# A change to a kernel

A Trainium2 kernel in raw Bass. Each change is traced through the code before it is run; then its result is given, and at the end why.

## The inputs

From the reference program:

~~~python
D_MODEL = 1024
BATCH = 1
SEQ = 512
DEPTH = 2
HEAD_DIM = 64
NSA_HEADS = 8
NSA_KV_HEADS = 2
NSA_GROUP = NSA_HEADS // NSA_KV_HEADS
SB_HEADS = 8
CMP_BLOCK = 32
CMP_STRIDE = 16
SLC_BLOCK = 64
SLC_TOPK = 16
WINDOW = 512
WIN_QBLOCK = 128
SLC_QCHUNK = 64
SB_QBLOCK = 128
D_FF = 2816
CONV_WIDTH = 3
ROPE_THETA = 10000.0
RMS_EPS = 1e-6
NEG_INF = -1e30
FORCE_BONUS = 1e4
NSA_WIDTH = NSA_HEADS * HEAD_DIM
KV_WIDTH = NSA_KV_HEADS * HEAD_DIM
SB_WIDTH = SB_HEADS * HEAD_DIM
IN_SPLITS = (NSA_WIDTH, 6 * KV_WIDTH, 3 * NSA_HEADS, 3 * SB_WIDTH, 2 * D_MODEL)
IN_WIDTH = sum(IN_SPLITS)
DEPTH_2 = 1
NA_HEADS = 8
NA_WIDTH = NA_HEADS * HEAD_DIM
NA_ROWS = 8
NA_COLS = 16
GRID_W = 64
DIL_PAIRS = ((128, 1), (512, 4), (2048, 16))
NB_GROUPS = len(DIL_PAIRS)
NB_HEADS_PER_GROUP = 4
NB_HEADS = NB_GROUPS * NB_HEADS_PER_GROUP
NB_WIDTH = NB_HEADS * HEAD_DIM
ALIBI_MAX_EXP = 8.0
LOCAL_QBLOCK = 64
N_IN = 3 * NA_WIDTH + 3 * NB_WIDTH + 2 * D_MODEL
NORM_EPS = 1e-6
def setup_inputs(seed=0):
    out = dict(first_inputs(seed))
    for name, value in second_inputs(seed + 1).items():
        if name != "x":
            out[name + "_2"] = value
    return out
def setup_inputs(seed=0):
    import zlib
    import numpy as np
    out = dict(_drawn_inputs(seed))
    spreads = {}
    factors = {'ck_pe': 28.492,
     'ck_b1': 48.519,
     'cv_pe': 4.859,
     'cv_b1': 7.888,
     'conv_b': 4.051,
     'g_post_ffn': 3.237,
     'ffn1_pre_g_2': 3.345,
     'ffn1_post_g_2': 4.931,
     'na_rpb_2': 2.773,
     'mix_post_g_2': 2.782,
     'ffn2_pre_g_2': 3.945,
     'ffn2_post_g_2': 5.8}
    for name, (base, spread) in spreads.items():
        noise = np.random.default_rng([zlib.crc32(name.encode()), seed]).standard_normal(out[name].shape)
        drawn = base * np.exp(spread * noise) if base else spread * noise
        out[name] = jnp.asarray(drawn.astype(out[name].dtype))
    for name, factor in factors.items():
        out[name] = (out[name] * factor).astype(out[name].dtype)
    return out
~~~

## The kernel

This version passes the check below. Parts that the changes do not touch are left out, as marked.

~~~python
import concourse.bass as bass
from concourse import mybir
from contextlib import ExitStack
import numpy as np
P = 128
T = 512
D = 1024
KT = D // P
TT = T // P
HD = 64
FF = 2816
FT = FF // P
# ... lines 13 to 29 left out
def _columns(parts):
    cols, at = {}, 0
# ... lines 32 to 42 left out
WIN = 2 * P
NA_KIND, NA_COL, NA_V = (0, 1, 1, 2), (0, 8, 24, 32), ((0, 1), (4, 5), (5, 6), (2, 3))
V_COL = (0, 16, 32, 48, 8, 24, 40)
BAND_KEY, BAND_V = (0, 64, 192, 256), ((0, 1), (4, 5), (5, 6), (2, 3))
# ... lines 47 to 61 left out
def shape_constants():
    c, c2 = np.zeros((P, CONST_N), np.float32), np.zeros((P, CONST2_N), np.float32)
    def put(name, a):
        to, (at, n) = (c, CONST_COLS[name]) if name in CONST_COLS else (c2, CONST2_COLS[name])
        to[:a.shape[0], at:at + n] = a
    r = np.arange(P)
    put("ident", np.eye(P))
    put("negtri", np.where(r[:, None] >= r[None, :], -1.0, 0.0))
# ... lines 70 to 94 left out
def build(nc, A, consts, consts2, toep, out):
# ... lines 96 to 99 left out
    ctx = ExitStack()
    with ctx:
        def sem(name):
            return ctx.enter_context(nc.semaphore(name))
# ... lines 104 to 110 stand in the diff
        strict_bf = keep("strict_bf", [P, P], bf16)
        zeros_bf = keep("zeros_bf", [P, P], bf16)
        sums = keep("sums", [P, CH, TT])
        halfsum = keep("halfsum", [P, TT])
        root1 = keep("root1", [P, TT])
        root2 = keep("root2", [P, TT])
        eps = keep("eps", [P, 1])
        warm = keep("warm", [P, 4])
        keep("gap_small", [P, 16])
        x = keep("x", [P, TT, D])
        raw = keep("raw", [P, 2, 2048])
        whi = keep("whi", [P, 2, 2048], f32r)
        with ExitStack() as same:
            wlo_sum = same.enter_context(nc.sbuf_tensor("wlo_sum", [P, 2, 2048], f32))
        wlo = keep("wlo", [P, 2, 2048], f32r)
        sq = keep("sq", [P, 2, T])
        acc = keep("acc", [P, T])
        tmp = keep("tmp", [P, 2, T])
        rs, tg, tu = sq, sq, tmp
        sE = (sq, tmp)
        def C(name):
# ... lines 132 to 137 stand in the diff
                self.stack.__enter__()
                return self
            def get(self, name, shape, dt=f32):
                return self.stack.enter_context(nc.sbuf_tensor(name, shape, dt))
            def __exit__(self, *a):
                self.stack.__exit__(*a)
        hh = keep("hh", [P, KT, T], f32r)
        with Region() as r:
            gp_d = r.get("gp_d", [P, D])
        hl = keep("hl", [P, KT, T], f32r)
        with Region() as r:
# ... lines 149 to 171 left out
            with Region() as q:
                onhi = q.get("onhi", [P, 4, T], f32r)
                onlo = q.get("onlo", [P, 4, T], f32r)
                with Region() as n:
                    nqT = n.get("nqT", [P, 4, T])
                    kT = n.get("kT", [P, 4, T])
                    nv = n.get("nv", [P, TT, 4 * HD])
                    cs = n.get("cs", [P, 32, NCMP])
                    kcT = n.get("kcT", [P, 2, NCMP])
                    vc = n.get("vc", [NCMP, 2, HD])
# ... lines 182 to 185 left out
                    with Region() as m:
                        kvA = m.get("kvA", [P, 2, T])
                        kvB = m.get("kvB", [P, 2, T])
                        w1 = m.get("w1", [P, 2, CMPL, HD])
                        w2 = m.get("w2", [P, HD])
                        hid = m.get("hid", [P, 2 * NCMP])
                    with Region() as m:
                        nP = m.get("nP", [P, 3, 2, T])
                        nPT = m.get("nPT", [P, 2, 2, T])
                        sv = m.get("sv", [P, TT, 8 * HD])
                        skT = m.get("skT", [P, 4, T])
                        sqT = m.get("sqT", [P, 4, T])
                oshi = q.get("oshi", [P, 4, T], f32r)
# ... lines 199 to 206 stand in the diff
                    yhi = n.get("yhi", [P, KT, T], f32r)
                    ylo = n.get("ylo", [P, KT, T], f32r)
                    ga = n.get("ga", [P, T])
                    gb = n.get("gb", [P, T])
# ... lines 211 to 213 left out
        with Region() as r:
# ... lines 215 to 217 left out
            with Region() as q:
# ... lines 219 to 225 left out
                wsum = [[q.get(f"wsum_{name}{j}", [P, 3, 512], f32r) for name in ("hi", "lo")] for j in range(2)]
# ... lines 227 to 236 left out
            with Region() as q:
                cst2 = q.get("cst2", [P, CONST2_N])
                tab = q.get("tab", [P, 8, 8, BAND])
                with Region() as n:
                    bqT = n.get("bqT", [P, 3, 2, T])
                    bkT = n.get("bkT", [P, 3, 2, T])
                    with Region() as m:
                        bv0 = m.get("bv0", [P, 7, 4 * HD])
                        bv = m.get("bv", [P, 2, TT, 4 * HD])
# ... lines 246 to 256 left out
                with Region() as n:
                    av = n.get("av", [P, 7, 8 * HD])
# ... lines 259 to 282 left out
        def C2(name):
            at, n = CONST2_COLS[name]
            return cst2[:, at:at + n]
        pair = [ctx.enter_context(nc.psum_tensor(f"pair{i}", [P, 2, 512], f32)) for i in range(4)]
        bank = [pair[i // 2][:, i % 2, :] for i in range(8)]
# ... lines 288 to 294 left out
        SEMS = {}
        for name in """const_in const_rest const2_in table_in pos_in gp_in gp1_in gq_in zeros_set toep_zero toep_filled
            tables_t tables_copied ang_ready sin_done tables_ready negones_set
            tok_done sq0_done sq1_done half_set root1_done root2_done x_ready xg_ready turned hh_ready h_ready
# ... lines 299 to 305 stand in the diff
            bqk_act bqk_dve dtab_set dil_scores dil_biased dil_exp dil_scaled dil_transposed dil_copied dil_pv ob_copied ln_done lse_ready lseT_done lseT_ready mx_ready aexp_done
            hs_copied hs_set hs_hi hs_ready ws_set ws_hi raw_lo prod_done s1_done s2_done c22_done c_done silu_done mul_done a2_hi
            alpha_ready alpha_b alpha_used ob_hi ob_ready out_st""".split():
            SEMS[name] = sem(name)
        S = type("Named", (), SEMS)
        NSA = [step for t in range(4) for step in [(t, None, None)] + [(t, b, i) for b in range(2) for i in range(TT)]]
        NSA_SCORES = [k for k, step in enumerate(NSA) if step[1] is not None]
# ... lines 313 to 318 stand in the diff
        DIL = [(0, t, i, (i,)) for t in range(2) for i in range(TT)] + [(g, t, 2 * u, (2 * u, 2 * u + 1)) for g in (1, 2) for t in range(2) for u in range(2)]
        ND, DIL_END = len(DIL), (4, 8, 10, 12, 14, 16)
        DIL_KIND = [(0, 0), (0, 1), (0, 2), (1, 0), (1, 1), (1, 2), (2, 2), (2, 0), (2, 1)]
        DIL_UNITS = [(DEPTH * VL + u // 2, u % 2) for u in range(34, 43)]
        NA_UNITS = [(DEPTH * VL + u // 2, u % 2) for u in range(43, 49)]
        def held(s0, i):
            return (2 * s0 + i) % 4
        def at_unit(v, s0, j):
            return v + (s0 + j) // 2, (s0 + j) % 2
        def spare(hi, lo):
            return [t.rearrange("p k c -> p (k c)") for t in (hi, lo)]
# ... lines 330 to 337 left out
        def quarters(u0, q):
            return (pair[u0 % 2], pair[1 - u0 % 2]) if q == 0 else (pair[2], pair[3])
# ... lines 340 to 351 left out
        def _(sp):
# ... lines 353 to 404 left out
            for l in range(DEPTH):
                for kv, name in enumerate(("ck", "cv")):
                    for d in range(2):
                        sp.dma_start(perows[:, 2 * l + kv, d * HD:(d + 1) * HD], A[name + "_pe"][l]).then_inc(S.table_in, 16)
                    sp.dma_start(cb1[kv * HD:(kv + 1) * HD, l:l + 1], A[name + "_b1"][l].rearrange("(p o) -> p o", o=1)).then_inc(S.table_in, 16)
# ... lines 410 to 414 left out
            for l in range(DEPTH):
# ... lines 416 to 425 left out
                for kv, name in enumerate(("ck", "cv")):
                    for d in range(2):
                        sp.dma_start(w1[d * HD:(d + 1) * HD, kv], A[name + "_w1"][l].rearrange("(p d) h -> d p h", d=HD)).then_inc(S.cmp_in, 16)
                    sp.dma_start(w2[kv * HD:(kv + 1) * HD, :], A[name + "_w2"][l]).then_inc(S.cmp_in, 16)
# ... lines 430 to 437 left out
                sp.wait_ge(S.so_lo, 4 * l + 4)
# ... lines 439 to 486 left out
        def _(pool):
            pool.memset(warm[:, 0:1], 0.0).then_inc(lo_ready, 2)
            def rest(v, s):
                pool.wait_ge(hi_ready, 2 * v + s + 1)
                pool.tensor_tensor(wlo[:, s, :], raw[:, s, :], whi[:, s, :].bitcast(f32), ALU.subtract).then_inc(lo_ready, 1)
# ... lines 492 to 497 left out
            def valued_rest(u):
                s = u % 2
                pool.wait_ge(hi_ready, u + 1)
                pool.tensor_tensor(wlo[:, s, 0:VN], raw[:, s, 0:VN], whi[:, s, 0:VN].bitcast(f32), ALU.subtract).then_inc(lo_ready, 1)
# ... lines 502 to 523 left out
            def sums_rest(u0, g):
                with pool.Fori(0, PAIRS) as i:
                    for q in range(2):
# ... lines 527 to 533 left out
                        pool.tensor_tensor(block_a(wlo, s, 1, 0), block_a(wlo_sum, s, 1, 0), block_a(whi, s, 1, 0).bitcast(f32),
                                           ALU.subtract).then_inc(lo_ready, 1)
            def spare_rest(u, to):
                hi, lo = to
                pool.wait_ge(hi_ready, u + 1)
                pool.tensor_tensor(lo, raw[:, u % 2, :], hi.bitcast(f32), ALU.subtract).then_inc(lo_ready, 1)
# ... lines 540 to 565 left out
        def _(act):
# ... lines 567 to 585 left out
            def post_root(v, s, b, i, s0):
# ... lines 587 to 594 left out
                act.activation(root1[:, i:i + 1], root1[:, i:i + 1], ACT.Exp, scale=-0.5).then_inc(S.root1_done, 1)
            def pre_root(m, i, first=False):
# ... lines 597 to 604 left out
                act.activation(root2[:, i:i + 1], root2[:, i:i + 1], ACT.Exp, scale=-0.5).then_inc(S.root2_done, 1)
# ... lines 606 to 693 left out
            with act.Fori(0, DEPTH) as l:
# ... lines 695 to 719 left out
                act.activation(nv[:, 0:2, :], pair[2][:, :, 0:2 * P], ACT.Copy).then_inc(S.v_ready, 1)
# ... lines 721 to 723 left out
                act.activation(gate[:, 2:4, :], pair[3][:, :, 2 * P:VG], ACT.Sigmoid).then_inc(S.gate_ready, 1)
# ... lines 725 to 729 left out
                def sb_qk(c, s):
                    tile(v0 + 3 + c, s, 0)
                    act.activation((sqT, skT)[c][:, 2 * s], bank[2 * s][:, :], ACT.Copy, scale=QSCALE if c == 0 else 1.0).then_inc(S.sqk_act, 1)
# ... lines 733 to 741 left out
                for g in range(2):
                    act.activation(kcT[(1 - g) * HD:(2 - g) * HD, 1], bank[4][g * HD:(g + 1) * HD, 0:NCMP], ACT.Copy)
# ... lines 744 to 746 left out
                act.activation(cs[:, :, :], cs[:, :, :], ACT.Exp).then_inc(S.cs_exp, 1)
                sb_qk(1, 1)
                def sb_v(s):
                    tile(v0 + 5, s, 0)
                    act.activation(sv[:, 0:2, s * 256:(s + 1) * 256], bank[7][:, :].rearrange("p (i c) -> p i c", i=2), ACT.Copy).then_inc(S.sqk_act, 1)
                def nsa_exp(a):
# ... lines 753 to 755 left out
                    for hf in range(2):
                        o = act.activation(nP[:, a % 3, hf, 0:w], nP[:, a % 3, hf, 0:w], ACT.Exp, scale=-1.0,
                                           bias=nstat[:, 0, 2 * a + hf:2 * a + hf + 1], accum_out=nstat[:, 1, 2 * a + hf:2 * a + hf + 1])
                    o.then_inc(S.nsa_exp, 1)
                def nsa_copy(k):
# ... lines 761 to 764 left out
                    act.activation(nPT[:, k % 2, :, 0:w], pair[2][:, :, 0:w], ACT.Copy).then_inc(S.nsa_copied, 1)
# ... lines 766 to 780 left out
                nsa_upper(3)
                act.preload_act_table_set("natural_log_exp_and_others")
                def sb_softplus(n):
                    w = sb_step(n)[2]
                    e = sE[n % 2][:, :, 0:w]
                    act.wait_ge(S.z_done, SBN * l + n + 1)
                    if n >= 2:
                        act.wait_ge(S.L_ready, SBN * l + n - 1)
                    act.activation(e, pair[n % 3][:, :, 0:w], ACT.Abs)
                    act.drain()
                    act.activation(e, e, ACT.Exp, scale=-1.0)
                    act.drain()
                    act.activation(e, e, ACT.Ln, bias=1.0).then_inc(S.l_done, 1)
                sb_softplus(0)
                for n in range(SBN):
                    if n + 1 < SBN:
                        sb_softplus(n + 1)
                    if n == 7:
                        upper(v0 + 6, 1)
                    w = sb_step(n)[2]
                    act.wait_ge(S.arg_done, SBN * l + n + 1)
                    if n >= 3:
                        act.wait_ge(S.spv_done, SBN * l + n - 2)
                    act.activation(sW[:, n % 3, :, 0:w], pair[n % 3][:, :, 0:w], ACT.Exp).then_inc(S.w_ready, 1)
                upper(v0 + 7, 0)
                act.wait_ge(S.spv_done, SBN * (l + 1))
                act.wait_ge(S.gate0_copied, l + 1)
                act.activation(ga[:, :], ga0[:, :], ACT.Sigmoid).then_inc(S.gates_set, 1)
                act.wait_ge(S.y_set, 8 * l + 1)
                tile(v0 + 6, 1, 0)
# ... lines 811 to 817 left out
                with act.Fori(0, FH) as i:
                    for s in range(2):
                        v = v0 + 16 + i
                        f = 2 * i + s
                        for mt, dst in ((0, tg), (1, tu)):
# ... lines 823 to 826 left out
                            at = 176 * l + f + FT * mt
                            act.activation(dst[:, 0], bank[2 * s + mt][:, :], ACT.Identity,
                                           bias=convc[:, bass.ds(at + 132, 1)], scale=convc[:, bass.ds(at + 88, 1)]).then_inc(S.aff_done, 1)
# ... lines 830 to 950 left out
            for u in range(9):
# ... lines 952 to 975 left out
                if u == 4:
                    act.wait_ge(S.bqk_dve, 3)
                    act.activation(bv0[0:HD, 4:7], bv0[HD:P, 0:3], ACT.Copy).then_inc(S.bqk_act, 1)
# ... lines 979 to 1009 left out
            for u, (v, s) in enumerate(NA_UNITS):
# ... lines 1011 to 1035 left out
                if u == 1:
                    act.wait_ge(S.mx_ready, 1)
                    act.activation(alp[:, :, :], alp[:, :, :], ACT.Exp).then_inc(S.aexp_done, 1)
# ... lines 1039 to 1064 left out
        def _(dve):
# ... lines 1066 to 1068 left out
            def lower(m, tiles, s0):
                for h, i in tiles:
                    dve.wait_ge(S.hh_ready, 8 * m + 2 * i + h + 1)
                    dve.tensor_tensor(hl[:, 4 * h:4 * h + 4, i * P:(i + 1) * P], bank[4 * h + held(s0, i)][:, :].rearrange("p (k c) -> p k c", k=4),
                                      hh[:, 4 * h:4 * h + 4, i * P:(i + 1) * P].bitcast(f32), ALU.subtract).then_inc(S.h_ready, 1)
            def by_tokens(s0, n, b, gp, scale=1.0, xg=None, gq=None, gp1=None, gp1_n=0):
# ... lines 1075 to 1091 left out
                dve.tensor_scalar(halfsum[:, :], sums[:, 0], 1.0 / D, EPS, ALU.mult, ALU.add).then_inc(S.half_set, 1)
# ... lines 1093 to 1123 left out
            def merged(v, s, yn, hi, lo, gab, first=None):
                for b, (vv, ss) in enumerate(((v, s), (v + s, 1 - s))):
                    tile(vv, ss, 1)
                    dve.wait_ge(S.gates_set, 2 * yn + b + 1)
                    at = first if first is not None and b == 0 else 2 * ss + 1
                    dve.tensor_tensor(tmp[:, b], bank[at][:, :], gab[b][:, :], ALU.mult).then_inc(dve_read, 1)
                dve.drain()
                dve.tensor_tensor(YSUM[:, :], tmp[:, 0], tmp[:, 1], ALU.add).then_inc(S.y_set, 1)
                dve.wait_ge(S.y2_hi, yn + 1)
                dve.tensor_tensor(lo, YSUM[:, :], hi.bitcast(f32), ALU.subtract).then_inc(S.y_ready, 1)
# ... lines 1134 to 1139 left out
            dve.memset(negones[:, :], -1.0).then_inc(S.negones_set, 1)
# ... lines 1141 to 1145 left out
            dve.tensor_scalar(ang[:, :], trr[:, :], C("invfreq"), None, ALU.mult)
            dve.drain()
            def rounded(turn):
                dve.tensor_scalar(trn[:, :], ang[:, :], 1.0 / TWO_PI, turn, ALU.mult, ALU.add)
                dve.drain()
                dve.tensor_scalar(trn[:, :], trn[:, :], ROUND, None, ALU.add)
                dve.drain()
                dve.tensor_scalar(trn[:, :], trn[:, :], ROUND, None, ALU.subtract)
            def reduced(dst, add):
                src = ang
                for part in TURN_PARTS:
                    dve.drain()
                    dve.scalar_tensor_tensor(dst[:, :], trn[:, :], -part, src[:, :], ALU.mult, ALU.add)
                    src = dst
                dve.drain()
                if add:
                    dve.tensor_scalar(dst[:, :], dst[:, :], add, None, ALU.add)
# ... lines 1163 to 1179 left out
                lower(0, ((0, i), (1, i)), 0)
            reduced(trr, 0.0)
            rounded(0.25)
            reduced(ang, TWO_PI / 4)
# ... lines 1184 to 1189 stand in the diff
            dve.drain().then_inc(S.tables_ready, 1)
            with dve.Fori(0, DEPTH) as l:
                v0 = l * VL
                base = lambda c, l=l: l * c
                rope = []
                def roped(v, s, mt, scale, out, last_read):
# ... lines 1196 to 1203 left out
                    dve.tensor_tensor(out, tmp[:, 0], tmp[:, 1], ALU.add).then_inc(S.rope_done, 1)
# ... lines 1205 to 1211 left out
                def with_pe(dst, src, kv, first):
                    pe_row = peT[:, bass.ds(2 * l + kv, 1), first:first + 16].broadcast_to([P, CMPL, 16])
                    return dve.tensor_tensor(dst.rearrange("p (n c) -> p n c", c=16), src.rearrange("p (n c) -> p n c", c=16), pe_row, ALU.add)
# ... lines 1215 to 1224 left out
                dve.tensor_copy(nv[:, 2:4, :], pair[3][:, :, 0:2 * P]).then_inc(S.v_ready_dve, 1)
                def sb_qk(c, s):
                    tile(v0 + 3 + c, s, 1)
                    dve.tensor_scalar((sqT, skT)[c][:, 2 * s + 1], bank[2 * s + 1][:, :], QSCALE if c == 0 else 1.0, None, ALU.mult).then_inc(S.sqk_dve, 1)
                    dve.drain().then_inc(dve_read, 1)
                def sb_v(s):
                    tile(v0 + 5, s, 1)
                    dve.tensor_copy(sv[:, 2:4, s * 256:(s + 1) * 256], bank[7][:, :].rearrange("p (i c) -> p i c", i=2)).then_inc(S.sqk_dve, 1)
# ... lines 1233 to 1237 left out
                madd = C("cmpadd").rearrange("p (o i c) -> p o i c", o=1, i=TT).broadcast_to([P, 4, TT, NCMP])
                mmul = C("cmpmul").rearrange("p (o i c) -> p o i c", o=1, i=TT).broadcast_to([P, 8, TT, NCMP])
                for b in range(2):
                    dve.tensor_tensor(cs[:, :].rearrange("p (t g i) c -> p g t i c", g=2, i=TT)[:, b],
                                      bank[4 + b][:, :].rearrange("p (h i c) -> p h i c", h=4, i=TT)[:, :, :, 0:NCMP], madd, ALU.add)
# ... lines 1243 to 1262 left out
                def nsa_max(a):
# ... lines 1264 to 1268 left out
                    for hf in range(2):
                        o = dve.tensor_tensor_reduce(nP[:, a % 3, hf, 0:w], pair[a % 2][:, hf, 0:w], acc[:, T - w:T],
                                                     -1.0, 3e38, ALU.add, ALU.min, nstat[:, 0, 2 * a + hf:2 * a + hf + 1])
# ... lines 1272 to 1283 left out
                def cmp_copy(k):
# ... lines 1285 to 1287 left out
                    dve.tensor_copy(nPT[0:NCMP, k % 2, :, :], pair[2][0:NCMP, :, :]).then_inc(S.nsa_copied, 1)
                def nsa_lower(t):
                    dve.wait_ge(S.nsa_ohi, 4 * l + t + 1)
                    dve.tensor_tensor(onlo[:, t], bank[6][:, :], onhi[:, t].bitcast(f32), ALU.subtract).then_inc(S.nsa_ofree, 1)
# ... lines 1292 to 1303 left out
                    if k % 18 == 17:
                        sb_v(k // 18)
                nsa_lower(3)
                def sb_sums(n):
                    t, j, w = sb_step(n)
                    dve.drain()
# ... lines 1310 to 1323 stand in the diff
                    dve.drain()
                    dve.tensor_tensor(oslo[:, t], bank[6][:, :], oshi[:, t].bitcast(f32), ALU.subtract).then_inc(S.so_lo, 1)
                for n in range(SBN):
                    sb_sums(n)
                    if n % TT == 1 and n > TT:
                        sb_outputs(n // TT - 1)
                    if n == 9:
                        tile(v0 + 6, 0, 0)
                        dve.tensor_copy(ga0[:, :], bank[7][:, :]).then_inc(S.gate0_copied, 1)
# ... lines 1333 to 1338 left out
                with dve.Fori(0, FH) as i:
                    for s in range(2):
                        v = v0 + 16 + i
                        f = 2 * i + s
                        for mt, dst in ((0, tg), (1, tu)):
                            tile(v, s, mt)
                            at = 176 * l + f + FT * mt
                            dve.wait_ge(S.aff_done, 2 * FT * l + 2 * f + mt + 1)
                            ps = bank[2 * s + mt]
                            dve.scalar_tensor_tensor(dst[:, 0, 1:T], ps[:, 0:T - 1], convc[:, bass.ds(at + 44, 1)], dst[:, 0, 1:T], ALU.mult, ALU.add)
                            dve.drain()
                            o = dve.scalar_tensor_tensor(dst[:, 0, 2:T], ps[:, 0:T - 2], convc[:, bass.ds(at, 1)], dst[:, 0, 2:T], ALU.mult, ALU.add)
# ... lines 1351 to 1355 left out
                        dve.tensor_tensor(a1lo[:, bass.ds(f, 1)].rearrange("p o t -> p (o t)"), tu[:, 1],
                                          a1hi[:, bass.ds(f, 1)].rearrange("p o t -> p (o t)").bitcast(f32), ALU.subtract).then_inc(S.act_ready, 1)
# ... lines 1358 to 1360 left out
            def paired(u0, g):
# ... lines 1362 to 1369 left out
                def sums(i, q, first=False):
# ... lines 1371 to 1380 left out
                    dve.tensor_tensor(to(2), to(1), block_a(raw, s, 0, 0), ALU.add).then_inc(S.ws_set, 1)
                def last_sum(i, q):
                    s = (u0 + q) % 2
                    dve.drain()
                    dve.tensor_tensor(block_a(wlo_sum, s, 1, 0), block_a(raw, s, 0, 1),
                                      wsum_f[q][:, 2].rearrange("p (k c) -> p k c", k=4), ALU.subtract).then_inc(S.ws_set, 1)
                def raw_lower(i, q):
# ... lines 1388 to 1390 left out
                    dve.tensor_tensor(block_a(wlo, s, 1, 1), block_a(raw, s, 1, 1), block_a(whi, s, 1, 1).bitcast(f32), ALU.subtract).then_inc(S.raw_lo, 1)
# ... lines 1392 to 1405 left out
                def second_sum(i, q):
# ... lines 1407 to 1411 left out
                    dve.tensor_tensor(s2, ab[:, 1, 0:256], s1, ALU.add).then_inc(S.s2_done, 1)
                def last_quarter(i, q):
                    n = N0 + 2 * i + q
                    cd = quarters(u0, q)[1]
                    dve.drain()
                    dve.wait_ge(S.prod_done, 6 * n + 4)
                    dve.tensor_tensor(s4, cd[:, 1, 0:256], s2, ALU.add)
                    dve.drain()
                    dve.tensor_tensor(cd[:, 1, 0:256], cd[:, 0, 0:256], s4, ALU.add).then_inc(S.c22_done, 1)
                def late(i, q, h):
                    n = N0 + 2 * i + q
                    part = quarters(u0, q)[h][:, 1 - h, 0:256]
# ... lines 1424 to 1428 left out
                    dve.tensor_tensor(part, part, s2 if h else s4, ALU.add).then_inc(S.c_done, 1)
                    if h == 1 and q == 0:
                        dve.drain().then_inc(dve_read, 1)
                def product_lower(k):
                    dve.wait_ge(S.a2_hi, FT * g + k + 1)
                    dve.tensor_tensor(a2lo[:, k], a2[:, k], a2hi[:, k].bitcast(f32), ALU.subtract).then_inc(S.act_ready, 1)
                dve.drain()
                dve.tensor_tensor(first_block, hh[:, 0:4, 0:256].bitcast(f32), hl[:, 0:4, 0:256].bitcast(f32), ALU.add)
                dve.wait_ge(S.hs_copied, g + 1)
                for i in range(2):
                    o = dve.scalar_tensor_tensor(tokens(hsum_f[:, 1, 2], i), turned(0, i + 2), -1.0, tokens(hsum_f[:, 1, 1], i),
                                                 ALU.mult, ALU.subtract)
                o.then_inc(S.hs_set, 1)
                dve.drain()
                for i in range(2):
                    o = dve.tensor_tensor(turned(0, i + 2), tokens(first_block, i), turned(0, i + 2), ALU.subtract)
                o.then_inc(S.hs_set, 1)
                dve.drain()
                for i in range(2):
                    second = tokens(hsum_f[:, 1, 1], i)
                    o = dve.tensor_tensor(second, second, turned(0, i + 2), ALU.subtract)
                o.then_inc(S.hs_set, 1)
                dve.wait_ge(S.hs_hi, 4 * g + 1)
                dve.tensor_tensor(hsum[:, 1, 2], hsum_f[:, 1, 2], hsum[:, 0, 2].bitcast(f32), ALU.subtract).then_inc(S.hs_ready, 1)
                dve.wait_ge(S.hs_hi, 4 * g + 2)
                for i in range(2):
                    o = dve.tensor_tensor(tokens(hsum[:, 1, 0], i), turned(0, i + 2), tokens(hsum[:, 0, 0], i).bitcast(f32), ALU.subtract)
                o.then_inc(S.hs_ready, 1)
                whole_product(0)
                for i in range(2):
                    o = dve.tensor_tensor(turned(1, i), turned(1, i), tokens(hsum_f[:, 1, 1], i), ALU.subtract)
# ... lines 1460 to 1462 left out
                dve.tensor_tensor(hsum[:, 1, 1], hsum_f[:, 1, 1], hsum[:, 0, 1].bitcast(f32), ALU.subtract).then_inc(S.hs_ready, 1)
                whole_product(1)
                sums(0, 0, True)
                whole_product(2)
                last_sum(0, 0)
# ... lines 1468 to 1481 stand in the diff
                late(0, 0, 1)
                def up_period(i):
                    raw_lower(i + 1, 0)
                    second_sum(i, 1)
                    last_quarter(i, 1)
                    sums(i + 1, 1)
                    late(i, 1, 0)
                    last_sum(i + 1, 1)
# ... lines 1490 to 1492 left out
                with dve.Fori(0, PAIRS - 2) as i:
# ... lines 1494 to 1496 left out
                    last_quarter(i + 1, 0)
                    sums(i + 2, 0)
                    late(i + 1, 0, 0)
                    last_sum(i + 2, 0)
# ... lines 1501 to 1503 left out
                for q in range(2):
                    second_sum(PAIRS - 1, q)
                    last_quarter(PAIRS - 1, q)
# ... lines 1507 to 1519 left out
            def dil_bias(a):
# ... lines 1521 to 1525 left out
                for hf in range(2):
                    for m, i in enumerate(tiles):
                        h = 2 * t + hf
                        col = 16 * g + 4 * h + i
                        at = BAND_KEY[i] - P * i + P
                        far = dtab0[:, h, at:at + WIN] if g == 0 else dtab[:, 4 * (g - 1) + h]
                        o = dve.tensor_tensor_reduce(bP[:, a % 3, hf, m * P:m * P + n], pair[(a + 1) % 2][:, hf, m * P:m * P + n], far,
                                                     -1.0, 3e38, ALU.add, ALU.min, bstat[:, 0, col:col + 1])
                o.then_inc(S.dil_biased, 1)
            for u in range(9):
# ... lines 1536 to 1553 left out
                if u == 4:
                    dve.wait_ge(S.bqk_act, 3)
                    dve.tensor_copy(bv0[HD:P, 4:7], bv0[0:HD, 1:4]).then_inc(S.bqk_dve, 1)
# ... lines 1557 to 1570 left out
            dve.tensor_tensor(lse[:, :], lse[:, :], bstat[:, 0, :], ALU.subtract).then_inc(S.lse_ready, 1)
            def alpha_lower(t):
# ... lines 1573 to 1575 left out
                dve.tensor_tensor(oblo[:, t], bank[4 + t % 2][:, :], obhi[:, t].bitcast(f32), ALU.subtract).then_inc(S.ob_ready, 1)
# ... lines 1577 to 1644 left out
            def na_lower(t):
                dve.wait_ge(S.na_ohi, t + 1)
                dve.tensor_tensor(oalo[:, t], bank[6 + t % 2][:, :], oahi[:, t].bitcast(f32), ALU.subtract).then_inc(S.na_ofree, 1)
# ... lines 1648 to 1662 left out
        def _(pe):
# ... lines 1664 to 1704 left out
            def tokens_major(v, s, n, c0, outs):
                for i in range(TT):
                    b, at = outs(i)
# ... lines 1708 to 1717 left out
            def h_tiles(m):
                def ready(k):
# ... lines 1720 to 1758 left out
            def turn(m, xg, s0, i):
                for h in range(CH):
                    pe.wait_ge(S.xg_ready, 8 * m + 2 * i + h + 1)
                    for k in range(4):
                        at = h * 512 + k * P
                        o = pe.transpose(bank[4 * h + held(s0, i)][:, k * P:(k + 1) * P], xg[:, i % XH, at:at + P], ident)
                    o.then_inc(S.turned, 1)
            def first_in_halves(v, s, m, xg):
                opened(v, s)
                for q in range(2):
                    at = slice(256 * q, 256 * q + 256)
# ... lines 1770 to 1798 left out
            for i in range(TT):
                for h in range(CH):
                    pe.wait_ge(S.xg_ready, 2 * i + h + 1)
                    for k in range(4):
                        at = h * 512 + k * P
# ... lines 1804 to 1813 left out
            for l in range(DEPTH):
# ... lines 1815 to 1860 left out
                for h in range(8):
                    rows = slice((h % 2) * HD, (h % 2 + 1) * HD)
                    for i in range(TT):
                        at = ((h // 2) * TT + i) * 32
# ... lines 1865 to 1867 left out
                def sb_v(t, j):
# ... lines 1869 to 1871 left out
                    if j == 0 and t > 0:
                        pe.wait_ge((S.sqk_dve, S.sqk_act)[t % 2], 6 * l + 5 + (t - 1) // 2)
# ... lines 1874 to 1888 left out
                def nsa_transpose(k):
# ... lines 1890 to 1897 left out
                    else:
                        a = NSA_AT[k]
                        pe.wait_ge(S.nsa_scaled, NA_ * l + a + 1)
                        for hf in range(2):
                            for j in range(i + 1):
                                o = pe.transpose(pair[2][:, hf, j * P:(j + 1) * P], nP[:, a % 3, hf, j * P:(j + 1) * P], ident)
                    o.then_inc(S.nsa_transposed, 1)
                def nsa_values(k):
                    t, b, i = NSA[k]
                    pe.wait_ge(S.nsa_copied, NK * l + k + 1)
                    ob_ = bank[6]
                    if b is None:
                        if t >= 1:
                            pe.wait_ge(S.nsa_ofree, 4 * l + t)
                        for hf in range(2):
                            o = pe.matmul(ob_[hf * HD:(hf + 1) * HD, :], vc[:, t // 2, :], nPT[0:NCMP, k % 2, hf, :], start=True, stop=False)
                    else:
                        at = b * 2 * HD + (t // 2) * HD
                        for j in range(i + 1):
                            for hf in range(2):
                                o = pe.matmul(ob_[hf * HD:(hf + 1) * HD, i * P:(i + 1) * P], nv[:, j, at:at + HD],
                                              nPT[:, k % 2, hf, j * P:(j + 1) * P], start=False, stop=b == 1 and i == TT - 1 and j == i)
                    o.then_inc(S.nsa_pv, 1)
                pe.wait_ge(S.sqk_act, 6 * l + 3)
                pe.wait_ge(S.sqk_dve, 6 * l + 3)
                nsa_score(0)
                pe.wait_ge(S.sqk_act, 6 * l + 4)
                pe.wait_ge(S.sqk_dve, 6 * l + 4)
# ... lines 1926 to 1939 left out
                def z_scores(n):
                    t, j, w = sb_step(n)
                    if n >= 3:
                        pe.wait_ge(S.w_ready, SBN * l + n - 2)
                    for hf in range(2):
                        rows = slice(hf * HD, (hf + 1) * HD)
                        pe.matmul(pair[n % 3][:, hf, 0:w], skT[rows, t, j * P:(j + 1) * P], sqT[rows, t, j * P:T], start=True, stop=False)
                    for hf in range(2):
                        o = pe.matmul(pair[n % 3][:, hf, 0:P], ident_bf[:, :], strict_bf[:, :], start=False, stop=True)
                    o.then_inc(S.z_done, 1)
# ... lines 1950 to 1961 stand in the diff
                    ob_ = bank[6]
                    if j == TT - 1:
                        if t >= 1:
                            pe.wait_ge(S.so_lo, 4 * l + t)
                        else:
                            pe.wait_ge(S.nsa_ofree, 4 * l + 4)
                        add_zeros(6, True)
                    pe.wait_ge(S.w_ready, SBN * l + n + 1)
                    for hf in range(2):
                        h = 2 * t + hf
# ... lines 1972 to 1977 stand in the diff
                z_scores(2)
                def first_gated(c):
                    if c == 0:
                        opened(v0 + 6, 0)
                        pe.wait_ge(S.sqk_act, 6 * l + 6)
                        pe.wait_ge(S.sqk_dve, 6 * l + 6)
                    if c == KT:
                        pe.wait_ge(S.gate0_copied, l + 1)
# ... lines 1986 to 1990 left out
                for n in range(SBN):
                    if n < KT:
                        first_gated(n)
                    elif n >= SBN - 4:
                        first_gated(n - 4)
                    z_minus_sums(n)
                    if n >= 1:
                        sb_values(n - 1)
                        if n + 2 < SBN:
                            z_scores(n + 2)
                sb_values(SBN - 1)
                pe.wait_ge(S.w_ready, SBN * (l + 1))
                gated(v0 + 6, 1, (oshi, oslo), 4, lambda: pe.wait_ge(S.so_lo, 4 * l + 4))
# ... lines 2004 to 2015 left out
            def paired(u0, m, g, xg):
                N0 = PU * g
                def product(out, wt, inp, first=True):
                    for k in range(4):
                        for a, b in ((0, 0), (0, 1), (1, 0)):
                            o = pe.matmul(out, wt[a](k), inp[b](k), start=first and k == 0 and a + b == 0, stop=k == 3 and a == 1, skip_group_check=True)
# ... lines 2022 to 2083 left out
            def turned_band(g):
# ... lines 2085 to 2089 left out
                for i in range(TT):
                    for f in range(2):
                        at = (i % 2) * 256 + f * P
# ... lines 2093 to 2107 left out
            def dil_transpose(a):
# ... lines 2109 to 2111 left out
                for hf in range(2):
                    for b in range(2):
                        at = hf * WIN + b * P
# ... lines 2115 to 2211 left out
            def na_transpose(a):
# ... lines 2213 to 2217 left out
                for hf in range(2):
                    for b in range(2):
                        at = hf * WIN + b * P
# ... lines 2221 to 2270 left out
~~~

## The check

Each version is built for the chip and then run in the instruction-level simulator with its race detector on. The run must end, and the outputs must be finite and agree with the reference within bounds. A version can fail by a data race, a semaphore race, a deadlock, NaN or inf, wrong values, a read of memory that it has not written, or a refusal by the build. The simulator fills memory that was never written with NaN and refuses most reads of bytes that still belong to an earlier tile.

## Change 1, to the kernel above

~~~diff
--- before.py
+++ after.py
@@ -104,7 +104,7 @@
         def keep(name, shape, dt=f32):
             return ctx.enter_context(nc.sbuf_tensor(name, shape, dt))
         cst = keep("cst", [P, CONST_N])
-        keep("gap_diag", [P, 2, P])
+        neg_r = keep("neg_r", [P, 2, P], f32r)
         negones = keep("negones", [P, P])
         ident_bf = keep("ident_bf", [P, P], bf16)
         keep("gap_causal", [P, P], bf16)
@@ -132,6 +132,7 @@
             at, n = CONST_COLS[name]
             return cst[:, at:at + n]
         ident = C("ident")
+        SLR = 2 * P * (2 + 2 + 3 + 4)
         class Region:
             def __enter__(self):
                 self.stack = ExitStack()
@@ -199,8 +200,7 @@
                 oslo = q.get("oslo", [P, 4, T], f32r)
                 with Region() as n:
                     sL = n.get("sL", [P, 2, 2, T])
-                    sLs = n.get("sLs", [P, 3, 2, 3 * P])
-                    n.get("gap_sb", [P, 256])
+                    sLr = n.get("sLr", [P, 2, SLR], f32r)
                     sW = n.get("sW", [P, 3, 2, T])
                     ga0 = n.get("ga0", [P, T])
                 with Region() as n:
@@ -299,7 +299,7 @@
             rs_ready rope_done k_exchanged cmp_in kvAB_ready v_ready v_ready_dve gate_ready
             cmp_hid cmp_act cmp_out cmp_ready cs_done cs_masked cs_exp cs_probs
             nsa_scores nsa_max nsa_exp nsa_scaled nsa_transposed nsa_copied nsa_pv nsa_ohi nsa_ofree
-            sqk_act sqk_dve z_done l_done L_ready Ls_ready arg_done w_ready spv_done so_lo gate0_copied
+            sqk_act sqk_dve z_done l_done L_ready L_hi L_lo neg_set arg_done w_ready spv_done so_lo gate0_copied
             gates_set y_set y2_hi y_ready
             aff_done conv_done gelu_done act_mul act_hi_done act_ready
             bv_turned bv_act bv_dve aqk_act aqk_dve av_turned av_act av_dve tab_in namask_set na_scores na_biased na_exp na_scaled na_transposed na_copied na_pv na_ohi na_ofree
@@ -313,6 +313,10 @@
         NSA_AT = {k: a for a, k in enumerate(NSA_SCORES)}
         NK, NA_ = len(NSA), len(NSA_SCORES)
         SBN = 4 * TT
+        def sb_split(n):
+            t, j, w = sb_step(n)
+            at = (256 * (t % 2), 512, 1024, 1792)[TT - 1 - j]
+            return [sLr[:, x, at:at + 2 * w].rearrange("p (h c) -> p h c", h=2) for x in range(2)]
         def sb_step(n):
             j = TT - 1 - n % TT
             return n // TT, j, T - j * P
@@ -1184,6 +1188,8 @@
             dve.wait_ge(S.const_rest, 16)
             dve.tensor_copy(strict_bf[:, :], C("strictneg"))
             dve.tensor_copy(acc[:, 3 * P:T], C("causal"))
+            dve.tensor_copy(neg_r[:, 0], negones[:, :])
+            dve.tensor_copy(neg_r[:, 1], C("negtri")).then_inc(S.neg_set, 1)
             dve.wait_ge(S.sin_done, 2)
             dve.tensor_scalar(sinT[:, :], sinT[:, :], C("sinsign"), None, ALU.mult)
             dve.wait_ge(S.tables_copied, 1)
@@ -1310,14 +1316,13 @@
                     dve.wait_ge(S.l_done, SBN * l + n + 1)
                     if n >= 2:
                         dve.wait_ge(S.arg_done, SBN * l + n - 1)
-                    L, Ls = sL[:, n % 2], sLs[:, n % 3]
-                    dve.scalar_tensor_tensor(L[:, :, 0:w], pair[n % 3][:, :, 0:w], 0.0, sE[n % 2][:, :, 0:w], ALU.max, ALU.add).then_inc(S.L_ready, 1)
-                    if j > 0:
-                        dve.drain()
-                        o = dve.tensor_copy(Ls[:, :, 0:P], L[:, :, 0:P])
-                        if j < TT - 1:
-                            o = dve.tensor_tensor(Ls[:, :, P:w], L[:, :, P:w], sLs[:, (n - 1) % 3, :, 0:w - P], ALU.add)
-                        o.then_inc(S.Ls_ready, 1)
+                    L = sL[:, n % 2, :, 0:w]
+                    hi, lo = sb_split(n)
+                    dve.scalar_tensor_tensor(L, pair[n % 3][:, :, 0:w], 0.0, sE[n % 2][:, :, 0:w], ALU.max, ALU.add).then_inc(S.L_ready, 1)
+                    dve.drain()
+                    dve.tensor_copy(hi, L).then_inc(S.L_hi, 1)
+                    dve.drain()
+                    dve.tensor_tensor(lo, L, hi.bitcast(f32), ALU.subtract).then_inc(S.L_lo, 1)
                 def sb_outputs(t):
                     dve.wait_ge(S.spv_done, SBN * l + TT * t + TT)
                     dve.tensor_copy(oshi[:, t], bank[6][:, :])
@@ -1468,14 +1473,14 @@
                 raw_lower(0, 0)
                 sums(0, 1, True)
                 whole_product(3)
-                last_sum(0, 1)
                 second_sum(0, 0)
                 dve.wait_ge(S.hs_hi, 4 * g + 4)
                 for i in range(2):
                     o = dve.tensor_tensor(hl[:, 0:4, (i + 2) * P:(i + 3) * P], turned(1, i), hh[:, 0:4, (i + 2) * P:(i + 3) * P].bitcast(f32), ALU.subtract)
                 o.then_inc(S.hs_ready, 1)
+                last_quarter(0, 0)
+                last_sum(0, 1)
                 raw_lower(0, 1)
-                last_quarter(0, 0)
                 late(0, 0, 0)
                 sums(1, 0)
                 last_sum(1, 0)
@@ -1950,12 +1955,14 @@
                 def z_minus_sums(n):
                     t, j, w = sb_step(n)
                     pe.wait_ge(S.L_ready, SBN * l + n + 1)
-                    if j < TT - 1:
-                        pe.wait_ge(S.Ls_ready, (TT - 1) * 4 * l + (TT - 1) * t + TT - 1 - j)
+                    for m in range(1, TT - j):
+                        for part in sb_split(n - m):
+                            for hf in range(2):
+                                pe.matmul(pair[n % 3][:, hf, m * P:w], neg_r[:, 0], part[:, hf, :], start=False, stop=True, skip_group_check=True)
+                    for ready, part in zip((S.L_hi, S.L_lo), sb_split(n)):
+                        pe.wait_ge(ready, SBN * l + n + 1)
                         for hf in range(2):
-                            pe.matmul(pair[n % 3][:, hf, P:w], negones[:, :], sLs[:, (n - 1) % 3, hf, 0:w - P], start=False, stop=True, skip_group_check=True)
-                    for hf in range(2):
-                        o = pe.matmul(pair[n % 3][:, hf, 0:w], C("negtri"), sL[:, n % 2, hf, 0:w], start=False, stop=True, skip_group_check=True)
+                            o = pe.matmul(pair[n % 3][:, hf, 0:w], neg_r[:, 1], part[:, hf, :], start=False, stop=True, skip_group_check=True)
                     o.then_inc(S.arg_done, 1)
                 def sb_values(n):
                     t, j, w = sb_step(n)
@@ -1972,6 +1979,7 @@
                         o = pe.matmul(ob_[hf * HD:(hf + 1) * HD, j * P:T], sv[:, j, h * HD:(h + 1) * HD], sW[:, n % 3, hf, 0:w], start=False, stop=j == 0)
                     o.then_inc(S.spv_done, 1)
                 pe.wait_ge(S.nsa_max, NA_ * (l + 1))
+                pe.wait_ge(S.neg_set, 1)
                 z_scores(0)
                 z_scores(1)
                 pe.wait_ge(S.nsa_copied, NK * (l + 1))
~~~

### Trace

1. The hunks, in order.
 - `gap_diag` becomes `neg_r`, [P,2,P] f32r, the same 1024 B.
 - `SLR = 2*P*11 = 2816`.
 - `sLs` (9216 B) and `gap_sb` (1024 B) become `sLr` [P,2,2816], 22528 B.
 - Semaphore `Ls_ready` goes; `L_hi`, `L_lo`, `neg_set` come.
 - `sb_split(n)` indexes `sLr`.
 - DVE fills `neg_r`.
 - `sb_sums` writes hi and lo instead of running sums.
 - In `paired`, `last_sum(0, 1)` and `last_quarter(0, 0)` move.
 - `z_minus_sums` multiplies every earlier part of the same t.
 - PE gains a wait on `neg_set`.

2. `neg_r`: who writes it before PE reads? `dve.tensor_copy(neg_r[:, 0], negones[:, :])` follows the `negones` memset with several drains between. `negtri` is read after `dve.wait_ge(S.const_rest, 16)`. The increment is on the second copy, and PE has `pe.wait_ge(S.neg_set, 1)` before `z_scores(0)`. The Trainium skill gives VectorE a strict FIFO queue. This closes.

3. `sb_split` by hand. j=3: w=128, start 0 or 256, 256 columns. j=2: 512 to 1024. j=1: 1024 to 1792. j=0: 1792 to 2816. The last column equals SLR. For n=3 (j=0, w=512) and m=1, part n=2 has 384 columns and the output `128:512` has 384; m=3 gives 128 and 128. Shapes agree, and both matmul operands are f32r.

4. Are parts overwritten while PE still reads them? DVE at n waits for `arg_done` ≥ 16l+n-1, so trip n-2 has finished. n=4 writes column 256 while trip 3 may still read column 0: separate. n=5 rewrites 512; trip 3, the last reader, is done. n=6 and n=7 likewise, and n=8 returns to column 0 after trip 6. At n=0 of the next layer, DVE has already waited for all `spv_done` in `sb_outputs(3)`. Closed by the parity slot and the two-trip wait.

5. Are parts read before they are written? PE waits `L_hi` and `L_lo` at 16l+n+1 before using part n. Earlier parts n-m were waited for in their own trips. Inside DVE, drains stand between L, hi and lo. The `L_ready` wait stays, so DVE has finished reading `pair[n%3]` before PE adds to it. `sL` is now read by DVE alone. These close.

6. The moved block in `paired`. `ws_set` and `raw_lo` increments keep their order; only `c22_done` comes earlier. `last_quarter(0,0)` waits for `prod_done` 6n+4 of quarter 0, whose DVE inputs `sums(0,0)`, `last_sum(0,0)` and `raw_lower(0,0)` all come before it. PE's product order is in left-out lines, so a dependence on `last_sum(0,1)` cannot be shown from the print. `last_quarter` keeps its drains.

7. Space: where do the bytes after `sLr` now fall? Regions release and reuse addresses as stacks, as `wlo_sum` over `wlo` shows. Offsets count from the base after `onlo`. `oshi` and `oslo` take 0 to 16384, and `sL` 16384 to 24576. Before: `sLs` plus gap to 34816, `sW` to 47104, `ga0` to 49152. After: `sLr` to 47104, `sW` 47104 to 59392, `ga0` 59392 to 61440.

8. What else lives there? The earlier region holds nqT 8192, kT 8192, nv 4096, cs 3968 (NCMP 31), kcT 248, vc 512: 25208 B plus lines 182 to 185. Call the sum X. Then nP takes 12288 and nPT 8192, so `sv` starts at X+20480, followed by `skT` and `sqT`, 8192 B each. All three are live in this phase: `z_scores` reads `skT` and `sqT`, and `sb_values` reads `sv[:, j, ...]`. Freedom from overlap now needs X+20480 ≥ 61440, so X ≥ 40960; the old layout needed only X ≥ 28672.

9. Can the unseen lines make X that large? The Trainium skill's SBUF page gives about 208 KiB usable, 212992 B. Kept tensors: x 16384; raw, whi, wlo 49152; sq 4096, acc 2048, tmp 4096; hh and hl 32768; total 108544. `neg_r` and `negones` add 1536, the four bf16 squares 1024, and the named constants at least 3040: 114144. `onhi` and `onlo` bring 130528. The first region ends at X+45056 beyond that. With X=40960 the sum is 216544, over 212992 even before the tables of lines 149 to 171. Since the passing kernel fits, X is at most 37408, and lower once the rope tables and `convc` are counted.

10. So `sv` starts between 49152 and 57888, inside the new `sW` range of 47104 to 59392. For example, X=28672 puts `sv` at 49152 to 57344, across all three `sW` slots, with `skT` behind it. `ga0` also lands on one of the live tiles.

11. Is the new overlap ordered? `act.activation(sW[:, n % 3, :, 0:w], ...)` waits `arg_done` 16l+n+1 and, from n=3, `spv_done` 16l+n-2. PE issues `z_minus_sums(n)`, then `sb_values(n - 1)`, which reads `sv`, then `z_scores(n + 2)`, which reads `skT` and `sqT`. ACT's write at n may start as soon as `z_minus_sums(n)` completes, while `sb_values(n-1)` is reading `sv`. With `sv` at 49152, `sW` slot 0 (47104 to 51200) reaches it through its second half, hf=1, at 49152 to 51200, which is `sv[:, 0]`. At n=3 ACT writes that half while only `spv_done` for trip 0 is waited; `sb_values(3)`, with j=0, then reads `sv[:, 0]` overwritten. Later trips meet it unordered as well: ACT writes n=4 in slot 1 (51200 to 55296, `sv[:, 1]` and `sv[:, 2]`) while trip 3 may run. No wait covers `sv` against `sW`, since they were disjoint before.

12. Later aliases: `ga` at 49152 now lies in `sW`, but ACT waits for all `spv_done` first; `nP` and `nPT` under `sLr` are finished, since `nsa_lower(3)` precedes the first `sb_sums`. These close.

13. Weighed: the splitting, the slot reuse and the waits are sound. The growth of 12288 B pushes `sW` and `ga0` onto `sv` or `skT`, which PE still reads. This rests on the byte bound because lines 182 to 185 are left out. The forecast is an unordered access between ACT's `sW` write and PE's reads, ahead of wrong values, which the same overlap would also give.

Verdict before the run: it fails with a data race (chance of passing: 30 in 100).

### Result

The version read memory that it had not written, or went out of bounds.

~~~text
RuntimeError: Attempt to read data for sbuf tensor sv (id: 70) accessed memory that's potentially conflicting with
  - sW (line 142, 
~~~

## Trying a fix

Steps 8 to 11 found it: `sW` has moved onto `sv`, which `sb_values` still reads. The message names `sv` (id 70) and `sW`; line 142 is the allocation in `Region.get`, and the text is cut there. A repair must save 12288 B, so that `ga0` again ends at 49152.

~~~diff
--- before.py
+++ after.py
@@ -200,7 +200,6 @@
                 oslo = q.get("oslo", [P, 4, T], f32r)
                 with Region() as n:
-                    sL = n.get("sL", [P, 2, 2, T])
                     sLr = n.get("sLr", [P, 2, SLR], f32r)
-                    sW = n.get("sW", [P, 3, 2, T])
+                    sW = n.get("sW", [P, 2, 2, T])
                     ga0 = n.get("ga0", [P, T])
                 with Region() as n:
@@ -790,5 +789,5 @@
                     act.wait_ge(S.z_done, SBN * l + n + 1)
                     if n >= 2:
-                        act.wait_ge(S.L_ready, SBN * l + n - 1)
+                        act.wait_ge(S.L_lo, SBN * l + n - 1)
                     act.activation(e, pair[n % 3][:, :, 0:w], ACT.Abs)
                     act.drain()
@@ -804,7 +803,7 @@
                     w = sb_step(n)[2]
                     act.wait_ge(S.arg_done, SBN * l + n + 1)
-                    if n >= 3:
-                        act.wait_ge(S.spv_done, SBN * l + n - 2)
-                    act.activation(sW[:, n % 3, :, 0:w], pair[n % 3][:, :, 0:w], ACT.Exp).then_inc(S.w_ready, 1)
+                    if n >= 2:
+                        act.wait_ge(S.spv_done, SBN * l + n - 1)
+                    act.activation(sW[:, n % 2, :, 0:w], pair[n % 3][:, :, 0:w], ACT.Exp).then_inc(S.w_ready, 1)
                 upper(v0 + 7, 0)
                 act.wait_ge(S.spv_done, SBN * (l + 1))
@@ -1317,5 +1316,5 @@
                     if n >= 2:
                         dve.wait_ge(S.arg_done, SBN * l + n - 1)
-                    L = sL[:, n % 2, :, 0:w]
+                    L = sE[n % 2][:, :, 0:w]
                     hi, lo = sb_split(n)
                     dve.scalar_tensor_tensor(L, pair[n % 3][:, :, 0:w], 0.0, sE[n % 2][:, :, 0:w], ALU.max, ALU.add).then_inc(S.L_ready, 1)
@@ -1977,5 +1976,5 @@
                     for hf in range(2):
                         h = 2 * t + hf
-                        o = pe.matmul(ob_[hf * HD:(hf + 1) * HD, j * P:T], sv[:, j, h * HD:(h + 1) * HD], sW[:, n % 3, hf, 0:w], start=False, stop=j == 0)
+                        o = pe.matmul(ob_[hf * HD:(hf + 1) * HD, j * P:T], sv[:, j, h * HD:(h + 1) * HD], sW[:, n % 2, hf, 0:w], start=False, stop=j == 0)
                     o.then_inc(S.spv_done, 1)
                 pe.wait_ge(S.nsa_max, NA_ * (l + 1))
~~~

Computing `L` in place in `sE` frees 8192 B and a two-slot `sW` frees 4096 B, so `ga0` ends at 49152 again. ACT now waits for `L_lo` of trip n-2 before refilling `sE`, and for `spv_done` of trip n-2 before refilling `sW`. PE issues `sb_values(n - 2)` before `z_minus_sums(n)`, so neither wait adds a cycle. The moved `last_quarter(0, 0)` may still deadlock against left-out PE lines, and a left-out use of `sL` is possible. Chance of passing: 77 in 100.

The patched version passed the check.

The run confirms that the patched layout passes the check; it was not run on a chip. The patch cures the overlap. It gives up `sL` and one slot of `sW`, and `arg_done` with PE's order already implied both new waits. The order of `sb_values(n - 2)` before `z_minus_sums(n)` bears only on the `spv_done` wait. For `L_lo`, ACT has already waited for `arg_done` of trip n-2, which PE gives after its own wait on `L_lo`. That neither wait adds a cycle was not measured. "A repair must save 12288 B" holds only at X = 28672; a larger X needs 40960 − X. The moved `last_quarter(0, 0)` and `last_sum(0, 1)` were not tested alone.

## Why change 1 failed

The deciding rule is the code's region layout together with the check's ban on reading another tile's bytes. Before the change, `sW` and `ga0` ended at 49152, no later than the start of `sv`; disjoint bytes protected these lines, and no semaphore did. A chip would be harmed: by the code the values are overwritten before PE reads them (not run).

The trace in hindsight. Steps 7 to 10 reached the cause, and their sums hold on a recount. Steps 11 and 13 chose the wrong kind of failure. Step 6 was loose too: `s2_done` and `hs_ready`, not `c22_done` alone, now come before the `ws_set` of `last_sum(0, 1)`; the fault does not rest on it.

Step 11 called the overlap unordered, yet its own case, "`sb_values(3)`, with j=0, then reads `sv[:, 0]` overwritten", is ordered: `pe.wait_ge(S.w_ready, SBN * l + n + 1)` puts the read after ACT's write. An ordered read of replaced bytes is not a race but a read of another tile's data.

Its racing pair also fails at X = 28672: trip 4 writes at `sv[:, 1]` and `sv[:, 2]`, while trip 3 reads `sv[:, 0]`. A later pair is unordered by the code: trip 5 writes 55296–56320 while `sb_values(4)` may read `sv[:, 3]` at 55808–56320. The step skipped trips 0 to 2 as well. At that X, trip 0 makes the first write onto `sv`. Trip 1 writes 1024 B at 53248, the start of `sv[:, 2]`, and `sb_values(1)` is the first to read overwritten bytes.

Step 13 then ranked a possible race above this certain read, without checking that wait. The patched version has neither overlap.

To carry over. When a tile grows inside a region that shares bytes with a sibling region, add up where it and every later tile now fall against what is still live; then check how the overwriting write is ordered. After the last read and the last write of the old tile it is safe, before a read it makes that a read of another tile's data, and unordered against a read or a write it is a race.
